# Two transformer blocks with hybrid attention, product-key experts and gated feed-forward

A Trainium2 kernel in Tile, and a series of changes to it. Each change is traced through the code, then its result is given.

The kernel streams float32 weights from DRAM through four `wr` slots, and `Stream` splits each into a high and a low float32r part so that three matmuls in `mm3` approximate a float32 product. The first block runs windowed and latent attention while `ada_rest` computes the modulation columns of `mod` alongside. It then picks 128 experts per token with `level1` and `level2`: the first 128 tokens gather expert rows by indirect DMA, and the other 384 use dense expert matmuls weighted from `ring`. The second block has windowed averages, attention and a gated feed-forward layer. Tile derives all semaphores from the tile accesses, and the pools' tags and `bufs` counts decide when a slot may be written again.

## The inputs

The reference program's inputs, by name, type and shape:

~~~text
x: float32 [1, 512, 1024]
c: float32 [1, 1024]
w_ada: float32 [1, 1024, 6144]
b_ada: float32 [1, 6144]
w_in: float32 [1, 1024, 1184]
swa_sink: float32 [1, 8]
mla_q_norm: float32 [1, 256]
w_mla_q_up: float32 [1, 256, 768]
mla_kv_norm: float32 [1, 128]
w_mla_kv_up: float32 [1, 128, 1024]
out_norm_swa: float32 [1, 512]
out_norm_mla: float32 [1, 512]
w_out: float32 [1, 1024, 1024]
w_peer_query: float32 [1, 1024, 2048]
peer_sub_keys: float32 [1, 8, 2, 128, 128]
peer_expert_u: float32 [1, 16384, 1024]
peer_expert_v: float32 [1, 16384, 1024]
final_norm: float32 [1024]
norm1_g_2: float32 [1, 1024]
w_in_2: float32 [1, 1024, 1280]
q_norm_g_2: float32 [1, 64]
k_norm_g_2: float32 [1, 64]
pool_w_2: float32 [1, 4, 128, 128]
pool_b_2: float32 [1, 4, 128]
pool_scale_2: float32 [1, 512]
w_out_2: float32 [1, 1024, 1024]
norm2_g_2: float32 [1, 1024]
w_gate_2: float32 [1, 1024, 2816]
w_up_2: float32 [1, 1024, 2816]
w_down_2: float32 [1, 2816, 1024]
~~~

## The kernel

This version passes the check below. Parts that the changes do not touch are left out, as marked.

~~~python
from contextlib import ExitStack
import numpy as np
import concourse.bass as bass
import concourse.tile as tile
from concourse import mybir
from concourse._compat import with_exitstack
FT = mybir.dt.float32
FR = mybir.dt.float32r
F16 = mybir.dt.float16
BF = mybir.dt.bfloat16
I32 = mybir.dt.int32
U32 = mybir.dt.uint32
AF = mybir.ActivationFunctionType
OP = mybir.AluOpType
AX = mybir.AxisListType
PSUM = bass.MemoryType.PSUM
P = 128
S = 512
D = 1024
NB = S // P
KD = D // P
EPS = 1e-6
NEG = -1e30
LOWEST = -3.0e38
FF = 2816
NF = FF // P
THETA = 10000.0
TD = S - P
CH = (44, 42, 42)
RING = 65
GS = 8
GU = 16
GSCALE = 4096.0
WR, WH, SD = 4, 5, 2
RB = 1
ACT_OJ = 3
SH_BUILD, SH_EARLY, SH_MID, SH_LATE = 1.0, 1.0, 3.0, 3.0
V_BADA = 0
V_QN = 48
V_KVN = 50
V_ON = 51
V_N1 = 59
V_QG = 67
V_KG = 68
V_PB = 69
V_PS = 73
V_N2 = 77
V_SINK = 85
NVEC = 93
C_ID, C_RS, C_RM, C_RA, C_BD, C_MASK = 0, 128, 256, 384, 512, 640
NCONST = 640 + 384
class Stream:
    def __init__(self, nc, pool):
        self.nc, self.pool, self.items, self.out, self.raw = nc, pool, [], {}, {}
        self.d = self.s = 0
    def add(self, key, src, dest=None, lo=None):
        self.items.append((key, src, dest, lo))
    def _load(self):
        key, src, _, _ = self.items[self.d]
        n = src.shape[1]
        raw = self.pool.tile([P, 512], FT, name=f"wr{self.d}", tag="wr", bufs=WR)
        self.nc.sync.dma_start(raw[:, :n], src)
        self.raw[self.d] = raw[:, :n]
        self.d += 1
    def _split(self):
# ... lines 66 to 71 left out
        if dest is None:
            hi = self.pool.tile([P, 512], FR, name=f"wh{i}", tag="wh", bufs=WH)[:, :n]
            lo = self.pool.tile([P, 512], FR, name=f"wl{i}", tag="wl", bufs=WH)[:, :n]
        else:
            hi, lo = dest()
        self.nc.scalar.activation(hi, raw, AF.Copy)
        (lo_eng or self.nc.vector).tensor_tensor(lo, raw, hi.bitcast(FT), op=OP.subtract)
        self.out[key] = (hi, lo)
        self.s += 1
    def fill(self):
        while self.d < min(self.s + WR, len(self.items)):
            self._load()
    def upto(self, key, ahead=SD):
        i = next(n for n, it in enumerate(self.items) if it[0] == key)
        while self.s <= min(i + ahead, len(self.items) - 1):
            if self.items[self.s][2] is not None and self.s > i:
                break
            self._split()
        self.fill()
    def get(self, key, ahead=SD):
        self.upto(key, ahead)
        return self.out.pop(key)
@with_exitstack
def body(ctx, tc, a):
    nc = tc.nc
    V, A, G, T = nc.vector, nc.scalar, nc.gpsimd, nc.tensor
    def pool(st, name, bufs=1, side="left", **kw):
        return st.enter_context(tc.tile_pool(name=name, bufs=bufs, side=side, reuse_waits="tile", **kw))
    def psum(st, name, bufs=8):
        return pool(st, name, bufs, space=PSUM)
    keep = pool(ctx, "keep")
    small = pool(ctx, "small", 4)
    wst = pool(ctx, "wst")
    xd = nc.dram_tensor("x_mid", (S, D), FT, kind="Internal").ap()
    vec = keep.tile([P, NVEC], FT, name="vec")
    con = keep.tile([P, NCONST - 384], FT, name="con")
    ident = con[:, C_ID:C_ID + P]
    mod = keep.tile([P, 48], FT, name="mod")
    ones = keep.tile([P, 1], FT, name="ones")
    V.memset(ones, 1.0)
    ws = Stream(nc, wst)
    def rstd(ss, n, inv, nm):
        t = small.tile([P, n], FT, name=f"rs_t{nm}", tag=f"rs_t{n}")
        V.tensor_scalar(t, ss, inv, EPS, op0=OP.mult, op1=OP.add)
        return rsqrt(t, n, nm)
    def rsqrt(t, n, nm):
        r = small.tile([P, n], FT, name=f"rs_r{nm}", tag=f"rs_r{n}")
        u = small.tile([P, n], FT, name=f"rs_u{nm}", tag=f"rs_u{n}")
# ... lines 120 to 126 left out
    def mm3(out, lh, ll, rh, rl, start, stop):
        T.matmul(out, lh, rh, start=start, stop=False)
        T.matmul(out, lh, rl, start=False, stop=False)
        T.matmul(out, ll, rh, start=False, stop=stop)
    def lin(pt, w, kt, o, xh, xl):
        for k in range(kt):
            wh, wl = w[k // 4]
            c = slice(k % 4 * P, (k % 4 + 1) * P)
            mm3(pt[:, o], wh[:, c], wl[:, c], xh(k), xl(k), k == 0, k == kt - 1)
    ALL = slice(0, S)
    def mod_row(ps, tag, row, c0, nm):
        for k0 in range(0, KD, 2):
            pt = ps.tile([P, 2 * P], FT, name=f"{nm}{k0}", tag=tag)
            for k in range(k0, k0 + 2):
                T.matmul(pt[:, (k - k0) * P:(k - k0 + 1) * P],
                         mod[:, c0 + k:c0 + k + 1].to_broadcast([P, P]), ident, start=True, stop=True)
            A.activation(row[:, k0 * P:(k0 + 2) * P], pt, AF.Copy)
    def transposed(pl, ps, xn, dst, gain, bias, nm, lo_eng=None, tag="ps"):
        for k0 in range(0, KD, 4):
            pt = ps.tile([P, 4, P], FT, name=f"{nm}pt{k0}", tag=tag)
            for k in range(4):
                T.transpose(pt[:, k], xn[:, (k0 + k) * P:(k0 + k + 1) * P], ident)
            t = pl.tile([P, 4, P], FT, name=f"{nm}t{k0}", tag="nt", bufs=2)
# ... lines 150 to 157 left out
            A.activation(h, t, AF.Copy)
            (lo_eng or V).tensor_tensor(l, t, h.bitcast(FT), op=OP.subtract)
    def attend(pl, ps, qf, kf, vf, pairs, scale, nm, done, mask=None, sink=None):
        units = [(j, b, e) for j in range(len(pairs)) for b in range(NB) for e in range(2)]
        st = {}
        def keys(b):
            return (max(b - 1, 0), min(b + 2, NB)) if mask is not None else (0, NB)
        def scores(u):
            j, b, e = units[u]
            h = pairs[j][e]
            k0, k1 = keys(b)
            n = (k1 - k0) * P
            sc = ps.tile([P, 512], FT, name=f"{nm}sc{u}", tag="sc", bufs=4)
# ... lines 171 to 180 left out
        def soft_max(u):
            s = st[u]
            h = pairs[units[u][0]][units[u][2]]
            mx = small.tile([P, 1], FT, name=f"{nm}mx{u}", tag="mx")
            V.tensor_reduce(mx, s["sc"][:, :s["n"]], axis=AX.X, op=OP.max)
            s["nm"] = small.tile([P, 1], FT, name=f"{nm}nm{u}", tag="nm")
# ... lines 187 to 191 left out
        def soft_exp(u):
            s = st[u]
            h = pairs[units[u][0]][units[u][2]]
            s["p"] = pl.tile([P, 512], FT, name=f"{nm}p{u}", tag="pp", bufs=5)
            s["rs"] = small.tile([P, 2], FT, name=f"{nm}rs{u}", tag="rs", bufs=6)
            A.activation(s["p"][:, :s["n"]], s["sc"][:, :s["n"]], AF.Exp, bias=s["nm"], scale=scale,
                         accum_out=s["rs"][:, 0:1])
            if sink is not None:
                A.activation(s["rs"][:, 1:2], sink[:, h:h + 1], AF.Exp, bias=s["nm"])
        def soft_norm(u):
            s = st[u]
            if sink is not None:
                V.tensor_add(s["rs"][:, 0:1], s["rs"][:, 0:1], s["rs"][:, 1:2])
            V.reciprocal(s["rs"][:, 0:1], s["rs"][:, 0:1])
            G.tensor_scalar(s["p"][:, :s["n"]], s["p"][:, :s["n"]], s["rs"][:, 0:1], None, op0=OP.mult)
        def flip(u):
            s = st[u]
            s["pt"] = ps.tile([P, 512], FT, name=f"{nm}pt{u}", tag="pt", bufs=2)
            for c in range(0, s["n"], P):
                T.transpose(s["pt"][:, c:c + P], s["p"][:, c:c + P], ident)
        def evac(u):
            s = st[u]
            s["pT"] = pl.tile([P, 512], FT, name=f"{nm}pT{u}", tag="pT", bufs=4)
            if u % 3 == 0:
                V.tensor_copy(s["pT"][:, :s["n"]], s["pt"][:, :s["n"]])
            else:
                A.activation(s["pT"][:, :s["n"]], s["pt"][:, :s["n"]], AF.Copy)
        po = {}
        def values(u):
            j, b, _ = units[u]
            if b == 0:
                po[j] = ps.tile([P, S], FT, name=f"{nm}po{j}", tag="po", bufs=2)
# ... lines 224 to 228 left out
            if b == NB - 1:
                done(j, po.pop(j))
            del st[u], st[u + 1]
        n = len(units)
        for u in range(-3, n + 2):
            if u + 3 < n:
# ... lines 235 to 247 left out
            yield
    def run(*gens):
        for g in gens:
            for _ in g:
                pass
    def rope(pl, ps, raw, rot, cos, sin, nm, rows=slice(0, P), tag="ps"):
        pr = ps.tile([P, S], FT, name=f"{nm}pr", tag=tag)
        T.matmul(pr, con[:, rot:rot + P], raw, start=True, stop=True)
        t = pl.tile([P, S], FT, name=f"{nm}rt", tag="rt", bufs=RB)
        u = pl.tile([P, S], FT, name=f"{nm}ru", tag="ru", bufs=RB)
        G.tensor_tensor(u[rows], raw[rows], cos[rows], op=OP.mult)
        V.tensor_mul(t[rows], pr[rows], sin[rows])
        V.tensor_add(t[rows], t[rows], u[rows])
        return t
# ... lines 262 to 273 left out
    def add_rows(key, src, ks):
        for k in ks:
            for n in range(2):
                cl = slice(n * 512, (n + 1) * 512)
                ws.add((key, k, n), src[k * P:(k + 1) * P, cl],
                       dest=lambda k=k, cl=cl: (wo[key, k][0][:, cl], wo[key, k][1][:, cl]))
    def rows_tiles(pl, key, ks):
        for k in ks:
            wo[key, k] = [pl.tile([P, D], FR, name=f"{key}{k}{c}") for c in "hl"]
    def take_rows(key, k):
        for n in range(2):
            ws.get((key, k, n), 0)
# ... lines 286 to 289 left out
    AHEAD = RING - CH[0]
    def add_u(b):
        for c in range(2):
            ws.add(("u", b, c), a["uT"][b][:, c * 512:(c + 1) * 512])
# ... lines 294 to 313 left out
    x = pool(rx, "x", side="right").tile([P, NB, D], FT, name="x")
    rm = ExitStack()
    mixT = pool(rm, "mixT", side="right").tile([P, 2, KD, S], FR, name="mixT")
# ... lines 317 to 321 left out
    cs = pa.tile([P, D], FT, name="cs")
    nc.scalar.dma_start(cs, a["c"].to_broadcast([P, D]))
    for b in range(NB):
        nc.sync.dma_start(x[:, b], a["x"][b * P:(b + 1) * P, :])
    nc.scalar.dma_start(vec, a["vecs"])
    nc.scalar.dma_start(con, a["consts"][:, :NCONST - 384])
    A.activation(cs, cs, AF.Silu)
    tabs = pq.tile([P, 2, S], FT, name="tabs")
    tabm = pa.tile([P, 3, S], FT, name="tabm")
    maskf = pq.tile([P, 384], FT, name="maskf")
# ... lines 332 to 334 left out
    maskb = pq.tile([P, 384], BF, name="maskb")
    identb = pq.tile([P, P], BF, name="identb")
    qs = pq.tile([P, 2, 4, S], FR, name="qs")
    ks = pq.tile([P, 2, S], FR, name="ks")
    va = pa.tile([P, NB, P], FT, name="va")
    def ada_dma(pl, m, eng, bufs):
        wa = pl.tile([P, D], FT, name=f"wa{m}", tag="wa", bufs=bufs)
        eng.dma_start(wa, a["w_adaT"][m * P:(m + 1) * P, :])
        return wa
    with ExitStack() as s1:
# ... lines 345 to 349 left out
        qa23["t"] = p0.tile([P, 2, KD, 256], FR, name="qa23")
        xnT = p0.tile([P, KD, S], FT, name="xnT")
        ss = small.tile([P, NB], FT, name="ss1", tag="ss4")
        for b in range(NB):
            sq = p0.tile([P, D], BF, name=f"sq1{b}", tag="xn", bufs=1)
# ... lines 355 to 357 left out
        for b in range(NB):
            xn = p0.tile([P, D], FT, name=f"xn{b}", tag="xn", bufs=1)
            V.tensor_scalar(xn, x[:, b], r1[:, b:b + 1], None, op0=OP.mult)
            for k0 in range(0, KD, 4):
                pt = ps.tile([P, 4, P], FT, name=f"xpt{b}_{k0}", tag="ps")
# ... lines 363 to 366 left out
        acc = [ps.tile([P, 512], FT, name=f"acc1{i}", tag="ps") for i in range(8)]
        for k in range(KD):
# ... lines 369 to 371 left out
            for m in (k, k + 8):
                w = was.pop(m)
                V.scalar_tensor_tensor(w, w, 1.0, cs, op0=OP.mult, op1=OP.mult, accum_out=mod[:, m:m + 1])
            V.tensor_add(mod[:, k:k + 9:8], mod[:, k:k + 9:8], vec[:, V_BADA + k:V_BADA + k + 9:8])
            V.tensor_scalar(mod[:, k + 8:k + 9], mod[:, k + 8:k + 9], 1.0, None, op0=OP.add)
            t = p0.tile([P, S], FT, name=f"h1{k}", tag="ht", bufs=2)
            V.tensor_scalar(t, xnT[:, k], mod[:, k + 8:k + 9], mod[:, k:k + 1], op0=OP.mult, op1=OP.add)
            A.activation(hT[:, k], t, AF.Copy)
            G.tensor_tensor(hl[:, k], t, hT[:, k].bitcast(FT), op=OP.subtract)
            w0 = ws.get(("in", k, 0), 1)
            w1 = ws.get(("in", k, 1), 1)
# ... lines 383 to 391 left out
        def raw_copy(pt, nm):
            raw = pb.tile([P, S], FT, name=nm, tag="raw", bufs=3)
            A.activation(raw, pt, AF.Copy)
            return raw
        def q_split(t, hi, lo, rows=slice(0, P)):
            A.activation(hi, t[rows], AF.Copy)
            G.tensor_tensor(lo, t[rows], hi.bitcast(FT), op=OP.subtract)
        raw_kr = raw_copy(acc[4], "rawkr")
        raw_ka = raw_copy(acc[5], "rawka")
        qa = {}
        for i in (2, 3):
            qa[i] = ps.tile([P, S], FT, name=f"qa{i}", tag="ps")
# ... lines 404 to 406 left out
            if i == 2:
                lss = small.tile([P, 2, NB], FT, name="lss", tag="lss")
                lj = pb.tile([P, 256], BF, name="lj", tag="lj", bufs=1)
# ... lines 410 to 412 left out
                lt = small.tile([P, 2, NB], FT, name="lt", tag="lt")
# ... lines 414 to 416 left out
                lat = p1.tile([P, NB, 384], FT, name="lat")
# ... lines 418 to 421 left out
        lT = p1.tile([P, 2, 3, S], FR, name="lT")
        for f in (2, 0, 1):
            pt = ps.tile([P, S], FT, name=f"lpt{f}", tag="ps")
            for b in range(NB):
                T.transpose(pt[:, b * P:(b + 1) * P], lat[:, b, f * P:(f + 1) * P], ident)
            g = vec[:, V_QN + f:V_QN + f + 1]
            A.activation(lT[:, 0, f], pt, AF.Copy, scale=g)
            V.scalar_tensor_tensor(lT[:, 1, f], pt, g, lT[:, 0, f].bitcast(FT), op0=OP.mult, op1=OP.subtract)
        s0.close()
        qm = pool(rp, "qm", side="right").tile([P, 8, S], FT, name="qm")
        vm = pool(rp, "vm", side="right").tile([P, NB, 512], FT, name="vm")
        pada = pool(rp, "pada", side="right")
        km = pool(rp, "km", side="right").tile([P, 8, S], FT, name="km")
        t = rope(pb, ps, raw_ka, C_RS, tabs[:, 0], tabs[:, 1], "ka")
        q_split(t, ks[:, 0], ks[:, 1])
        raws = {0: raw_copy(acc[6], "rawq0")}
        for i in range(4):
            if i < 3:
                raws[i + 1] = raw_copy(acc[7] if i == 0 else qa[i + 1], f"rawq{i + 1}")
            t = rope(pb, ps, raws[i], C_RS, tabs[:, 0], tabs[:, 1], f"q{i}")
            q_split(t, qs[:, 0, i], qs[:, 1, i])
            if i == 0:
                t = rope(pb, ps, raw_kr, C_RM, tabm[:, 1], tabm[:, 2], "kr", rows=slice(64, P))
                for h in range(8):
                    G.tensor_copy(km[64:, h], t[64:])
        for h in range(8):
            if h % 2 == 0:
                w = ws.get(("qup", h // 2))
            pt = ps.tile([P, S], FT, name=f"qu{h}", tag="ps")
            c = slice(h % 2 * 256, h % 2 * 256 + 256)
            lin(pt, [(w[0][:, c], w[1][:, c])], 2, ALL, lambda k: lT[:, 0, k], lambda k: lT[:, 1, k])
            V.tensor_mul(qm[:, h], pt, tabm[:, 0])
        for h in range(8):
            if h % 4 == 0:
                w = ws.get(("kup", h // 4))
            pt = ps.tile([P, S], FT, name=f"kup{h}", tag="ps")
            c = slice(h % 4 * P, (h % 4 + 1) * P)
            mm3(pt, w[0][:, c], w[1][:, c], lT[:, 0, 2], lT[:, 1, 2], True, True)
            A.activation(km[:64, h], pt[:64], AF.Copy)
        w = ws.get(("vup",))
        for b in range(NB):
            pt = ps.tile([P, 512], FT, name=f"vup{b}", tag="ps")
# ... lines 464 to 471 left out
    sums = small.tile([P, 2, NB], FT, name="sums", tag="sums")
    def attn_done(half, pc1):
        sq = pc1.tile([P, 4, S], FT, name=f"osq{half}", tag="osq")
        def done(j, po):
            f = 4 * half + j
            g = vec[:, V_ON + f:V_ON + f + 1]
            A.activation(mixT[:, 0, f], po, AF.Copy, scale=g)
            V.scalar_tensor_tensor(mixT[:, 1, f], po, g, mixT[:, 0, f].bitcast(FT), op0=OP.mult, op1=OP.subtract)
            A.activation(sq[:, j], po, AF.Square)
            if j == 3:
                pt = ps.tile([P, NB], FT, name=f"oss{half}", tag="po", bufs=2)
                for b in range(NB):
                    for i in range(4):
                        T.matmul(pt[:, b:b + 1], sq[:, i, b * P:(b + 1) * P], ones, start=i == 0, stop=i == 3)
                V.tensor_copy(sums[:, half], pt)
        return done
    def ada_rest(pl, ms, nm, bufs=2):
        prev = None
        if bufs == 1:
            for m in ms:
                w = ada_dma(pl, m, nc.gpsimd, 1)
                yield
                G.tensor_tensor(w, w, cs, op=OP.mult)
                yield
                A.activation(w, w, AF.Copy, accum_out=mod[:, m:m + 1])
                yield
            return
        for m in list(ms) + [None]:
            if m is not None:
                w = ada_dma(pl, m, nc.gpsimd, bufs)
                yield
            if prev is not None:
                G.tensor_tensor(prev[1], prev[1], cs, op=OP.mult)
                yield
                A.activation(prev[1], prev[1], AF.Copy, accum_out=mod[:, prev[0]:prev[0] + 1])
            if m is not None:
                prev = (m, w)
            yield
    def zip_run(main, side, every=1):
        n = 0
        for _ in main:
            n += 1
            if n % every == 0:
                next(side, None)
    ada = ada_rest(pada, range(16, 40), "a")
    zip_run(attend(pc, ps, lambda h: (qs[(h // 4) * 64:(h // 4) * 64 + 64, 0, h % 4],
                                      qs[(h // 4) * 64:(h // 4) * 64 + 64, 1, h % 4]),
                   lambda h: (ks[(h // 4) * 64:(h // 4) * 64 + 64, 0], ks[(h // 4) * 64:(h // 4) * 64 + 64, 1]),
                   lambda kt, h: va[:, kt, (h // 4) * 64:(h // 4) * 64 + 64],
                   [(j, j + 4) for j in range(4)], 64 ** -0.5, "sw", attn_done(0, pc1),
                   mask=(identb, maskb), sink=vec[:, V_SINK:V_SINK + 8]), ada)
    fa.close()
    rq.close()
# ... lines 525 to 529 left out
    def wo_loads():
        for k in range(4):
            for n in range(2):
                for _ in range(3):
                    yield
                ws.get(("wo", k, n), 0)
    wol = wo_loads()
    def both():
        while True:
            next(wol, None)
            next(ada, None)
            yield
    zip_run(attend(pc, ps, lambda h: (qm[:, h], None), lambda h: (km[:, h], None),
                   lambda kt, h: vm[:, kt, h * 64:(h + 1) * 64],
                   [(2 * j, 2 * j + 1) for j in range(4)], 96 ** -0.5, "ml", attn_done(1, pc1)), both())
    run(wol, ada)
    V.tensor_add(mod[:, 16:40], mod[:, 16:40], vec[:, V_BADA + 16:V_BADA + 40])
    V.tensor_scalar(mod[:, 32:40], mod[:, 32:40], 1.0, None, op0=OP.add)
    orr = rstd(sums.rearrange("p a b -> p (a b)"), 8, 1.0 / 512, "orr")
    fa.close()
    pps.close()
    rp.close()
# ... lines 552 to 555 left out
    ga = pd1.tile([P, D], FT, name="ga")
    mod_row(ps, "ps", ga, 16, "ga")
    rows_tiles(pd1, "wo", range(4, 8))
    for half in range(2):
        for b in range(NB):
# ... lines 561 to 563 left out
            for n in range(2):
                cl = slice(n * 512, (n + 1) * 512)
                pt = ps.tile([P, 512], FT, name=f"wo{half}{b}{n}", tag="ps")
# ... lines 567 to 570 left out
                t = pd.tile([P, 512], FT, name=f"wot{half}{b}{n}", tag="wot")
# ... lines 572 to 582 left out
    hD = pk.tile([P, 2, KD, TD], FR, name="hD")
    hn = pk.tile([P, D], FT, name="hn")
    gw0 = pk.tile([P, P], FT, name="gw0")
    idx = pk.tile([P, P], I32, name="idx")
    iT = pk.tile([P, 2, TD], F16, name="iT")
    iTn = pk.tile([P, TD], FT, name="iTn")
    gp = pk.tile([P, TD, 2], F16, name="gp")
    ioth = pk.tile([P, P], F16, name="ioth")
# ... lines 591 to 594 left out
    iotf = p1.tile([P, P], FT, name="iotf")
    G.iota(iotf, pattern=[[1, P]], base=0, channel_multiplier=0, allow_small_or_imprecise_dtypes=True)
    V.tensor_copy(ioth, iotf)
    h0 = p1.tile([P, 2, KD, P], FR, name="h0")
    gw = p1.tile([P, NB, P], FT, name="gw")
    ix = p1.tile([P, 2, NB, P], FT, name="ix")
    with ExitStack() as s2:
        pn = pool(s2, "pn", 2)
        for b in range(NB):
            sq = pn.tile([P, D], BF, name=f"sq2{b}", tag="sq", bufs=1)
            ss = small.tile([P, 1], FT, name=f"ss2{b}", tag="nss")
            A.activation(sq, x[:, b], AF.Square, accum_out=ss)
            r = rstd(ss, 1, 1.0 / D, f"n2{b}")
            xn = pn.tile([P, D], FT, name=f"xn2{b}", tag="xn")
            V.tensor_scalar(xn, x[:, b], r, None, op0=OP.mult)
            def dst(k0, b=b):
                if b == 0:
                    return h0[:, 0, k0:k0 + 4], h0[:, 1, k0:k0 + 4]
                c = slice((b - 1) * P, b * P)
                return hD[:, 0, k0:k0 + 4, c], hD[:, 1, k0:k0 + 4, c]
            transposed(pn, ps, xn, dst, lambda k: mod[:, 32 + k:33 + k], lambda k: mod[:, 24 + k:25 + k], f"n2{b}", G)
        ws.upto(("qy", 0, 1), 0)
        for k0 in range(0, KD, 4):
            pt = ps.tile([P, 4, P], FT, name=f"hn{k0}", tag="ps")
            t = pn.tile([P, 4, P], FT, name=f"hs{k0}", tag="hs")
# ... lines 620 to 625 left out
    ring = pool(rg, "ring", side="right").tile([P, RING, TD], FT, name="ring")
    qps = {}
    def query(m):
        w = [ws.get(("qy", m, c)) for c in range(2)]
        qps[m] = ps.tile([P, S], FT, name=f"qp{m}", tag="ps")
        lin(qps[m], w, KD, slice(0, P), lambda k: h0[:, 0, k], lambda k: h0[:, 1, k])
        lin(qps[m], w, KD, slice(P, S), lambda k: hD[:, 0, k], lambda k: hD[:, 1, k])
    def level1(m, top, tif):
        q = m % 2
        qy = pb.tile([P, S], FT, name=f"qy{m}", tag="qy")
        A.activation(qy, qps.pop(m), AF.Copy)
        if m + 1 < 16:
            query(m + 1)
        sk = pb.tile([P, P], FT, name=f"sk{m}", tag="sk")
        nc.scalar.dma_start(sk, a["subT"][:, m * P:(m + 1) * P])
        p2 = ps.tile([P, NB, P], FT, name=f"sco{m}", tag="ps")
        for b in range(NB):
            T.matmul(p2[:, b], qy[:, b * P:(b + 1) * P], sk, start=True, stop=True)
        sc = pb.tile([P, NB, P], FT, name=f"scs{m}", tag="scs", bufs=2)
        A.activation(sc, p2, AF.Copy)
        ti = pb.tile([P, NB, 16], U32, name=f"tpi{m}", tag="tpi")
        for b in range(NB):
            V.max(out=top[:, b, q, 0:8], in_=sc[:, b])
            V.max_index(out=ti[:, b, 0:8], in_max=top[:, b, q, 0:8], in_values=sc[:, b])
            V.match_replace(out=sc[:, b], in_to_replace=top[:, b, q, 0:8], in_values=sc[:, b], imm_value=LOWEST)
            V.max(out=top[:, b, q, 8:16], in_=sc[:, b])
            V.max_index(out=ti[:, b, 8:16], in_max=top[:, b, q, 8:16], in_values=sc[:, b])
        V.tensor_copy(tif[:, :, q], ti)
    def level2(h, top, tif):
        cand = pb.tile([P, NB, 80], FT, name=f"cand{h}", tag="cand")
        V.tensor_tensor(cand[:, :, 0:16], top[:, :, 0, 0:1].to_broadcast([P, NB, 16]), top[:, :, 1, :], op=OP.add)
        V.tensor_tensor(cand[:, :, 16:72].rearrange("p b (u w) -> p b u w", w=8),
                        top[:, :, 0, 1:8, None].to_broadcast([P, NB, 7, 8]),
                        top[:, :, 1, None, 0:8].to_broadcast([P, NB, 7, 8]), op=OP.add)
        V.tensor_tensor(cand[:, :, 72:80], top[:, :, 0, 8:16], top[:, :, 1, 0:1].to_broadcast([P, NB, 8]), op=OP.add)
        best = pb.tile([P, NB, 16], FT, name=f"best{h}", tag="best")
        pos = pb.tile([P, NB, 16], U32, name=f"pos{h}", tag="pos")
        for b in range(NB):
            V.max(out=best[:, b, 0:8], in_=cand[:, b])
            V.max_index(out=pos[:, b, 0:8], in_max=best[:, b, 0:8], in_values=cand[:, b])
            V.match_replace(out=cand[:, b], in_to_replace=best[:, b, 0:8], in_values=cand[:, b], imm_value=LOWEST)
            V.max(out=best[:, b, 8:16], in_=cand[:, b])
            V.max_index(out=pos[:, b, 8:16], in_max=best[:, b, 8:16], in_values=cand[:, b])
        sh = [P, NB, 16]
        pf = pb.tile(sh, FT, name=f"pf{h}", tag="pf")
        V.tensor_copy(pf, pos)
        t1 = pb.tile(sh, FT, name=f"t1{h}", tag="t1")
        V.tensor_scalar(t1, pf, 8.0, 0.0, op0=OP.subtract, op1=OP.max)
        ti = pb.tile(sh, I32, name=f"ti{h}", tag="ti")
        V.tensor_copy(ti, t1)
        V.tensor_scalar(ti, ti, 3, None, op0=OP.arith_shift_right)
        a1 = pb.tile(sh, FT, name=f"a1{h}", tag="a1")
        V.tensor_copy(a1, ti)
        V.tensor_scalar(t1, pf, 16.0, -8.0, op0=OP.is_ge, op1=OP.mult)
        V.tensor_add(t1, t1, pf)
        V.scalar_tensor_tensor(t1, a1, -8.0, t1, op0=OP.mult, op1=OP.add)
        V.tensor_scalar(pf, pf, 72.0, 0.0, op0=OP.subtract, op1=OP.max)
        V.tensor_add(a1, a1, pf)
        V.tensor_sub(t1, t1, pf)
        hs = slice(h * 16, (h + 1) * 16)
        ge = pb.tile(sh, FT, name=f"ge{h}", tag="ge")
        V.tensor_tensor(ge, best, best[:, :, 0:1].to_broadcast(sh), op=OP.subtract)
        A.activation(ge, ge, AF.Exp)
        for q, w in ((0, a1), (1, t1)):
            for k0, n in ((0, 8), (8, 16)):
                eq = pb.tile([P, NB, 8, n], FT, name=f"eq{h}_{q}_{k0}", tag="eq", bufs=3)
                V.tensor_tensor(eq, w[:, :, k0:k0 + 8, None].to_broadcast([P, NB, 8, n]),
                                iotf[:, None, None, 0:n].to_broadcast([P, NB, 8, n]), op=OP.is_equal)
                G.tensor_tensor(eq, eq, tif[:, :, q, None, 0:n].to_broadcast([P, NB, 8, n]), op=OP.mult)
                flush(2)
                eqs.append((ix[:, q, :, h * 16 + k0:h * 16 + k0 + 8], eq))
        gs = pb.tile([P, NB], FT, name=f"gs{h}", tag="gs")
        V.tensor_reduce(gs, ge, axis=AX.X, op=OP.add)
        V.reciprocal(gs, gs)
        V.tensor_tensor(gw[:, :, hs], ge, gs[:, :, None].to_broadcast(sh), op=OP.mult)
    eqs = []
    def flush(n=0):
        while len(eqs) > n:
            o, e = eqs.pop(0)
            V.tensor_reduce(o, e, axis=AX.X, op=OP.add)
    query(0)
    ada = ada_rest(pb, range(40, 48), "b", 1)
    for h in range(8):
        top = pb.tile([P, NB, 2, 16], FT, name=f"top{h}", tag="top")
        tif = pb.tile([P, NB, 2, 16], FT, name=f"tif{h}", tag="tif")
        level1(2 * h, top, tif)
        flush()
        level1(2 * h + 1, top, tif)
        level2(h, top, tif)
        for _ in range(3):
            next(ada, None)
    flush()
    run(ada)
    V.tensor_add(mod[:, 40:48], mod[:, 40:48], vec[:, V_BADA + 40:V_BADA + 48])
    V.scalar_tensor_tensor(idx, ix[:, 0, 0], 128.0, ix[:, 1, 0], op0=OP.mult, op1=OP.add)
    V.tensor_copy(gw0, gw[:, 0])
    for q in (1, 0, 2):
        pt = ps.tile([P, 512], FT, name=f"ixT{q}", tag="ps")
        for b in range(1, NB):
# ... lines 725 to 729 left out
        else:
            gt = pb.tile([P, TD], FT, name="gt", tag="qy")
            A.activation(gt, pt[:, :TD], AF.Copy, scale=GSCALE)
            V.tensor_copy(gp[:, :, 1], gt)
            V.tensor_tensor(gp[:, :, 0], gt, gp[:, :, 1], op=OP.subtract)
    s1.close()
    gp32 = gp.rearrange("p t c -> p (t c)").bitcast(FT)
# ... lines 737 to 741 left out
    act = pac.tile([P, P], FT, name="act")
    acc = pac.tile([P, D], FT, name="acc")
    vac = [ps.tile([P, 512], FT, name=f"vac{i}") for i in range(6)]
    starts = [sum(CH[:c]) for c in range(3)]
    def gate_hot(c, g, on_act):
        n, i0 = CH[c], starts[c]
        tt = slice(g * GS, (g + 1) * GS)
        oj = pg.tile([P, GS, P], F16, name=f"oj{c}_{g}", tag="oj", bufs=3)
# ... lines 750 to 756 left out
        oi = pg.tile([P, GS, 44], F16, name=f"oi{c}_{g}", tag="oi", bufs=1)
        V.tensor_tensor(oi[:, :, :n], iT[:, 0, tt, None].to_broadcast([P, GS, n]),
                        ioth[:, None, i0:i0 + n].to_broadcast([P, GS, n]), op=OP.is_equal)
        og = pg.tile([P, GS, 44], FT, name=f"og{c}_{g}", tag="og", bufs=3)
        V.tensor_tensor(og[:, :, :n], oi[:, :, :n], gp32[:, tt, None].to_broadcast([P, GS, n]), op=OP.mult)
        return c, g, oj, og
    def gate_sum(c, g, oj, og):
        n, i0 = CH[c], starts[c]
        tt = slice(g * GS, (g + 1) * GS)
        pt = ps.tile([P, GS, 44], FT, name=f"pG{c}_{g}", tag="pG")
# ... lines 767 to 776 left out
    def gate_group(c, g, on_act, lag=2):
        hot.append(gate_hot(c, g, on_act))
        if len(hot) > lag:
            gate_sum(*hot.pop(0))
    gact = {}
    def u_side(b):
        w = [ws.get(("u", b, c)) for c in range(2)]
        pa_ = ps.tile([P, TD], FT, name=f"pA{b}", tag="pA")
        lin(pa_, w, KD, slice(0, TD), lambda k: hD[:, 0, k], lambda k: hD[:, 1, k])
        gact[b] = ring[:, CH[0] + b] if b < AHEAD else pg.tile([P, TD], FT, name=f"ga{b}", tag="ga")
        A.activation(gact[b], pa_, AF.Gelu)
    def weigh(b):
        w = pg.tile([P, TD], FT, name=f"w{b}", tag="w", bufs=1)
        V.tensor_mul(w, gact.pop(b), ring[:, b % RING])
        wh = pg.tile([P, TD], FR, name=f"wwh{b}", tag="wwh")
        A.activation(wh, w, AF.Copy)
        wl = pg.tile([P, TD], FR, name=f"wwl{b}", tag="wwl")
        V.tensor_tensor(wl, w, wh.bitcast(FT), op=OP.subtract)
        return wh, wl
    def v_side(b, wh, wl):
        v = [ws.get(("v", b, n)) for n in range(2)]
        for t in range(3):
            sl = slice(t * P, (t + 1) * P)
            for n in range(2):
                mm3(vac[2 * t + n], wh[:, sl], wl[:, sl], v[n][0], v[n][1], b == 0, b == P - 1)
    units = []
    for j0 in range(0, P, GU):
        for i in range(GU):
            units.append(("u", j0 + i))
            if j0:
                units.append(("v", j0 - GU + i))
    units += [("v", j) for j in range(P - GU, P)]
    def gather(kind, j):
        r = pr.tile([P, D], FT, name=f"{kind}r{j}", tag="row")
        G.indirect_dma_start(out=r, out_offset=None, in_=a[kind],
                             in_offset=bass.IndirectOffsetOnAxis(ap=idx[:, j:j + 1], axis=0))
        if kind == "u":
            V.scalar_tensor_tensor(r, r, 1.0, hn, op0=OP.mult, op1=OP.mult, accum_out=act[:, j:j + 1])
            if j % GU == GU - 1:
                js = slice(j - GU + 1, j + 1)
                A.activation(act[:, js], act[:, js], AF.Gelu)
                V.tensor_mul(act[:, js], act[:, js], gw0[:, js])
        elif j == 0:
            V.tensor_scalar(acc, r, act[:, 0:1], None, op0=OP.mult)
        else:
            V.scalar_tensor_tensor(acc, r, act[:, j:j + 1], acc, op0=OP.mult, op1=OP.add)
    NG = TD // GS
# ... lines 824 to 833 left out
    share = [SH_BUILD if b in build else (SH_EARLY if b < AHEAD else (SH_MID if b < 64 else SH_LATE)) for b in range(P)]
    scale = len(units) / sum(share)
    due, done = 0.0, 0
    wts = weigh(0)
    for b in range(P):
# ... lines 839 to 847 left out
        v_side(b, *wts)
        if b + 1 < P:
            wts = weigh(b + 1)
        due += share[b] * scale
        while done < min(len(units), round(due)):
            gather(*units[done])
            done += 1
    while done < len(units):
        gather(*units[done])
        done += 1
    rg.close()
    rx = ExitStack()
    x = pool(rx, "x2", side="right").tile([P, NB, D], FT, name="x2")
    rm = ExitStack()
    mixT = pool(rm, "mixT2", side="right").tile([P, 2, KD, S], FR, name="mixT2")
# ... lines 863 to 865 left out
    gf = pf.tile([P, D], FT, name="gf")
# ... lines 867 to 869 left out
    fg = pf.tile([P, D], FT, name="fg")
    nc.scalar.dma_start(fg, a["final_norm"].to_broadcast([P, D]))
    for b in range(NB):
# ... lines 873 to 875 left out
        else:
            for n in range(2):
                cl = slice(n * 512, (n + 1) * 512)
                t = pf.tile([P, 512], FT, name=f"pt{b}_{n}", tag="pt", bufs=2)
                V.scalar_tensor_tensor(t, vac[2 * (b - 1) + n], 1.0 / GSCALE, gf[:, cl], op0=OP.mult, op1=OP.mult)
                V.tensor_add(x[:, b, cl], x[:, b, cl], t)
        ss = small.tile([P, 2], FT, name=f"fss{b}", tag="fss")
        sq = pf.tile([P, D], BF, name=f"fsq{b}", tag="fsq")
# ... lines 884 to 887 left out
        s2 = small.tile([P, 2], FT, name=f"fs2{b}", tag="fs2")
# ... lines 889 to 891 left out
        xn = pf.tile([P, D], FT, name=f"xn3{b}", tag="xn", bufs=2)
# ... lines 893 to 895 left out
        transposed(pf, ps, xn, lambda k0: (hT[:, k0:k0 + 4, bl], hl[:, k0:k0 + 4, bl]),
                   lambda k: vec[:, V_N1 + k:V_N1 + k + 1], None, f"n3{b}", G, tag="pA" if b % 2 else "pG")
    sp.close()
    s1.close()
# ... lines 900 to 902 left out
    tabs = pa.tile([P, 6, S], FT, name="tabs2")
    nc.scalar.dma_start(tabs, a["tabs"].rearrange("n p s -> p n s")[:, 5:11])
    pw = pa.tile([P, 4, P], FT, name="pw")
    nc.scalar.dma_start(pw, a["pool_w"].rearrange("g c d -> c g d"))
    qs = pa.tile([P, 2, 4, S], FR, name="qs2")
    ks = pa.tile([P, 2, S], FR, name="ks2")
    vn = pa.tile([P, NB, P], FT, name="vn2")
    mix2 = pa.tile([P, 2, KD, S], FR, name="mix2")
    with ExitStack() as s1:
        pb = pool(s1, "qb", 2)
        ps = psum(s1, "psq")
        def proj(ms):
            w = {m: [ws.get(("w2", m, c), 1 if len(ms) > 1 else SD) for c in range(2)] for m in ms}
            pt = {m: ps.tile([P, S], FT, name=f"w2p{m}", tag="ps") for m in ms}
            for o in ((slice(0, 256), slice(256, S)) if len(ms) > 1 else (ALL,)):
                for m in ms:
                    lin(pt[m], w[m], KD, o, lambda k: hT[:, k, o], lambda k: hl[:, k, o])
            return pt
        def qk_a(pt, gain, nm):
            raw = pb.tile([P, S], FT, name=f"{nm}raw", tag="qraw", bufs=3)
            V.tensor_copy(raw, pt)
            sq = pb.tile([P, S], FT, name=f"{nm}sq", tag="qsq")
            A.activation(sq, pt, AF.Square)
            return raw, sq
        def qk_b(raw, sq, gain, nm):
            pn = ps.tile([P, NB, 2], FT, name=f"{nm}pn", tag="ps")
            for b in range(NB):
                T.matmul(pn[:, b], sq[:, b * P:(b + 1) * P], con[:, C_BD:C_BD + P:64], start=True, stop=True)
            ss = small.tile([P, NB, 2], FT, name=f"{nm}ss", tag="qss")
            V.tensor_copy(ss, pn)
            return rstd(ss.rearrange("p b h -> p (b h)"), 8, 1.0 / 64, nm)
        def qk_c(raw, r, gain, nm):
            pb2 = ps.tile([P, NB, P], FT, name=f"{nm}pb", tag="ps")
            for b in range(NB):
                for j in range(2):
                    T.matmul(pb2[j * 64:(j + 1) * 64, b],
                             r[:, 2 * b + j:2 * b + j + 1].to_broadcast([P, 64]), ident, start=True, stop=True)
            V.scalar_tensor_tensor(raw, raw, gain, pb2.rearrange("p b t -> p (b t)"), op0=OP.mult, op1=OP.mult)
        def qk_d(raw, hi, lo, nm):
            t = rope(pb, ps, raw, C_RA, tabs[:, 0], tabs[:, 1], nm)
            A.activation(hi, t, AF.Copy)
            G.tensor_tensor(lo, t, hi.bitcast(FT), op=OP.subtract)
        def pool_a(g, pt):
            w = (2, 4, 8, 16)[g]
            pad = pb.tile([P, S + 16], FT, name=f"pad{g}", tag="pad")
# ... lines 948 to 951 left out
            while step < w:
                nx = pb.tile([P, S + 16], FT, name=f"win{g}_{step}", tag="win")
                V.tensor_tensor(nx[:, :n - step], cur[:, :n - step], cur[:, step:n], op=OP.add)
                cur, n, step = nx, n - step, step * 2
            av = pb.tile([P, S], FT, name=f"av{g}", tag="av")
# ... lines 957 to 959 left out
        def pool_b(g, av):
            py = ps.tile([P, S], FT, name=f"py{g}", tag="ps")
            T.matmul(py, pw[:, g], av, start=True, stop=True)
            V.tensor_scalar(av, py, vec[:, V_PB + g:V_PB + g + 1], vec[:, V_PS + g:V_PS + g + 1],
                            op0=OP.add, op1=OP.mult)
            A.activation(mix2[:, 0, 4 + g], av, AF.Copy)
            G.tensor_tensor(mix2[:, 1, 4 + g], av, mix2[:, 0, 4 + g].bitcast(FT), op=OP.subtract)
        kg, qg = vec[:, V_KG:V_KG + 1], vec[:, V_QG:V_QG + 1]
        todo = []
        def chain(pt, gain, hi, lo, nm):
            raw, sq = qk_a(pt, gain, nm)
            yield
            r = qk_b(raw, sq, gain, nm)
            yield
            qk_c(raw, r, gain, nm)
            yield
            qk_d(raw, hi, lo, nm)
        def vchain(pt):
            vt = pb.tile([P, S], FT, name="vt2", tag="vt", bufs=1)
            A.activation(vt, pt, AF.Copy)
            yield
            pv = ps.tile([P, 512], FT, name="pv2", tag="ps")
            for b in range(NB):
                T.transpose(pv[:, b * P:(b + 1) * P], vt[:, b * P:(b + 1) * P], ident)
            A.activation(vn, pv, AF.Copy)
        def pchain(g, pt):
            av = pool_a(g, pt)
            yield
            pool_b(g, av)
        def step():
            for g in list(todo):
                if next(g, 1) == 1:
                    todo.remove(g)
        pt = proj((4, 5))
# ... lines 994 to 1008 left out
    def done2(j, po):
        A.activation(mix2[:, 0, j], po, AF.Copy)
        V.tensor_tensor(mix2[:, 1, j], po, mix2[:, 0, j].bitcast(FT), op=OP.subtract)
    def w4_loads():
        for k in (4, 5, 6, 7):
            for n in range(2):
                for _ in range(3):
                    yield
                ws.get(("w4", k, n), 0)
    side = w4_loads()
    zip_run(attend(pc, ps, lambda h: (qs[(h // 4) * 64:(h // 4) * 64 + 64, 0, h % 4],
# ... lines 1020 to 1022 left out
                   [(j, j + 4) for j in range(4)], 64 ** -0.5, "at", done2), side)
    run(side)
    rm.close()
    s1 = ExitStack()
# ... lines 1027 to 1029 left out
    for half in (1, 0):
        if half == 0:
            pass
        for b in range(NB):
# ... lines 1034 to 1036 left out
            for n in range(2):
                cl = slice(n * 512, (n + 1) * 512)
                pt = ps.tile([P, 512], FT, name=f"w4{half}{b}{n}", tag="sc", bufs=4)
# ... lines 1040 to 1050 left out
    hq = p1.tile([P, 2, KD, S], FR, name="hq")
    hT, hl = hq[:, 0], hq[:, 1]
    fh = p1.tile([P, 2, NF, S], FR, name="fh")
    with ExitStack() as s2:
        ps = psum(s2, "psu")
        for b in range(NB):
            sq = pb.tile([P, D], BF, name=f"sq4{b}", tag="sq", bufs=1)
            ss = small.tile([P, 1], FT, name=f"ss4{b}", tag="nss")
            A.activation(sq, x[:, b], AF.Square, accum_out=ss)
            r = rstd(ss, 1, 1.0 / D, f"n4{b}")
            xn = pb.tile([P, D], FT, name=f"xn4{b}", tag="xn")
            V.tensor_scalar(xn, x[:, b], r, None, op0=OP.mult)
            bl = slice(b * P, (b + 1) * P)
            transposed(pb, ps, xn, lambda k0: (hT[:, k0:k0 + 4, bl], hl[:, k0:k0 + 4, bl]),
                       lambda k: vec[:, V_N2 + k:V_N2 + k + 1], None, f"n4{b}", G)
        def ffn_act(m, pg_, pu):
            sg = pb.tile([P, S], FT, name=f"sg{m}", tag="sg")
            A.activation(sg, pg_, AF.Silu)
            V.tensor_mul(sg, sg, pu)
            A.activation(fh[:, 0, m], sg, AF.Copy)
            V.tensor_tensor(fh[:, 1, m], sg, fh[:, 0, m].bitcast(FT), op=OP.subtract)
        prev = None
        for m in range(NF):
            keys = ("gate", "up")
            if m == 0:
                w = {c: [ws.get((c, m, i), 0) for i in range(2)] for c in keys}
                pt = {c: ps.tile([P, S], FT, name=f"{c}p{m}", tag="ps") for c in keys}
# ... lines 1078 to 1080 left out
            else:
                pt = {}
                for c in keys:
                    w = [ws.get((c, m, i)) for i in range(2)]
                    pt[c] = ps.tile([P, S], FT, name=f"{c}p{m}", tag="ps")
# ... lines 1086 to 1091 left out
    for n in range(2):
        cl = slice(n * 512, (n + 1) * 512)
        pd = [ps.tile([P, 512], FT, name=f"pd{n}_{b}", tag=f"pd{b}") for b in range(NB)]
        for k in range(NF):
            wh, wl = ws.get(("down", n, k))
            for b in range(NB):
                sl = slice(b * P, (b + 1) * P)
                mm3(pd[b], fh[:, 0, k, sl], fh[:, 1, k, sl], wh, wl, k == 0, k == NF - 1)
        for b in range(NB):
            V.tensor_add(x[:, b, cl], x[:, b, cl], pd[b])
# ... lines 1102 to 1104 left out
def _constants():
# ... lines 1106 to 1121 left out
    def table(dim):
        inv = (f(1.0) / (f(THETA) ** (np.arange(0, dim, 2, dtype=f) / f(dim)))).astype(f)
        ang = np.arange(S, dtype=f)[:, None] * inv[None, :]
        return np.cos(ang).T.astype(f), np.sin(ang).T.astype(f)
    tab = np.zeros((11, P, S), f)
    c, s = table(64)
    tab[0] = np.tile(c, (4, 1))
    tab[1] = np.tile(s, (4, 1))
    c, s = table(32)
    tab[2, :64] = 1.0
    tab[2, 64:96] = np.tile(c, (2, 1))
    tab[2, 96:112] = -s
    tab[2, 112:] = s
    tab[3, 64:] = np.tile(c, (4, 1))
    tab[4, 64:] = np.tile(s, (4, 1))
# ... lines 1137 to 1148 left out
def _pack(w):
    k, m = w.shape
    return np.ascontiguousarray(w.reshape(k // P, P, m // P, P).transpose(2, 1, 0, 3)).reshape(m // P, P, k)
def _rows(w):
    return np.ascontiguousarray(w.transpose(1, 0, 2)).reshape(P, -1)
def _cols(v):
    return np.ascontiguousarray(v.reshape(-1, P).T)
def _layout(inp):
# ... lines 1157 to 1172 left out
    vecs = np.concatenate([
        _cols(i["b_ada"][0]), _cols(i["mla_q_norm"][0]), _cols(i["mla_kv_norm"][0]),
        _cols(i["out_norm_swa"][0][order]), _cols(i["out_norm_mla"][0]), _cols(i["norm1_g_2"][0]),
        np.tile(i["q_norm_g_2"][0], 2)[:, None], np.tile(i["k_norm_g_2"][0], 2)[:, None],
# ... lines 1177 to 1190 left out
def kernel(**inputs):
# ... lines 1192 to 1195 left out
    for name, v in _layout(inputs).items():
        v = np.ascontiguousarray(v)
        arrays[f"in_{name}_dram"] = v
        args[name] = nc.dram_tensor(f"in_{name}_dram", v.shape, mybir.dt.from_np(v.dtype), kind="ExternalInput").ap()
    args["out"] = nc.dram_tensor("out_0_dram", (S, D), FT, kind="ExternalOutput").ap()
    with tile.TileContext(nc) as tc:
        body(tc, args)
    r = _run(nc, [arrays], core_ids=[0])
    return r.results[0]["out_0_dram"].reshape(1, S, D)
~~~

## The check

Each version is built for the chip and then run in the instruction-level simulator with its race detector on. The run must end, and the outputs must be finite and agree with the reference within bounds. A version can fail by a data race (a PSUM bank conflict among them), a semaphore race, a deadlock, NaN or inf, wrong values, a read of memory that it has not written, or a refusal by the build. The simulator fills memory that was never written with NaN and refuses most reads of bytes that still belong to an earlier tile. Tile gives a tile its slot at its first write; tiles of one tag take their slots in the order in which the code first writes them, while other ready work may be reordered; a deadlock over slots is found when the kernel is built.

## Change 1, to the kernel above

~~~diff
--- before.py
+++ after.py
@@ -203,7 +203,7 @@
             if sink is not None:
                 V.tensor_add(s["rs"][:, 0:1], s["rs"][:, 0:1], s["rs"][:, 1:2])
             V.reciprocal(s["rs"][:, 0:1], s["rs"][:, 0:1])
-            G.tensor_scalar(s["p"][:, :s["n"]], s["p"][:, :s["n"]], s["rs"][:, 0:1], None, op0=OP.mult)
+            G.tensor_scalar(s["p"][:, :s["n"]], s["p"][:, :s["n"]], s["rs"][:, 0:1], 0.0, op0=OP.mult, op1=OP.add)
         def flip(u):
             s = st[u]
             s["pt"] = ps.tile([P, 512], FT, name=f"{nm}pt{u}", tag="pt", bufs=2)
@@ -443,7 +443,7 @@
             if i == 0:
                 t = rope(pb, ps, raw_kr, C_RM, tabm[:, 1], tabm[:, 2], "kr", rows=slice(64, P))
                 for h in range(8):
-                    G.tensor_copy(km[64:, h], t[64:])
+                    V.tensor_copy(km[64:, h], t[64:])
         for h in range(8):
             if h % 2 == 0:
                 w = ws.get(("qup", h // 2))
@@ -513,7 +513,7 @@
             n += 1
             if n % every == 0:
                 next(side, None)
-    ada = ada_rest(pada, range(16, 40), "a")
+    ada = ada_rest(pada, range(16, 48), "a")
     zip_run(attend(pc, ps, lambda h: (qs[(h // 4) * 64:(h // 4) * 64 + 64, 0, h % 4],
                                       qs[(h // 4) * 64:(h // 4) * 64 + 64, 1, h % 4]),
                    lambda h: (ks[(h // 4) * 64:(h // 4) * 64 + 64, 0], ks[(h // 4) * 64:(h // 4) * 64 + 64, 1]),
~~~

The change gives the scaling `G.tensor_scalar` in `soft_norm` an added 0.0, moves the `km[64:, h]` copies to the vector engine, and extends the first `ada_rest` to column 48. Two things are to be checked: whether `mod[:, 40:48]` ends with one product sum and one bias per column after both `ada_rest` runs, and whether the copies read `t[64:]` before its `rt` slot is reused.

The first `ada_rest` now covers 32 columns, 16 to 47, and `run(wol, ada)` exhausts it ahead of the bias add and of `rp.close()`, which ends `pada`. The add over `mod[:, 16:40]` stops before column 40, so columns 40 to 47 hold a sum without bias. The second run multiplies the same eight weight blocks by `cs` and stores through `accum_out=mod[:, m:m + 1]`. That output replaces what was there: in the norm loop a fresh `ss` is filled the same way and read at once by `rstd`. One sum per column remains, and the add after `run(ada)` puts the bias on once.

Tag `rt` has `RB = 1` slot. The eight `V.tensor_copy` calls read the "kr" tile, and the next `rt` write is `V.tensor_mul` in `rope` for `q1`, written after them. A tile's release depends on all its accessors, so that write waits for the eight copies on whichever engine they run. They fill `km[64:, h]`, apart from the later `km[:64, h]`.

Adding 0.0 to the scaled probabilities leaves their values as they were.

Verdict: it passes the check.

Result: the version passed the check.

## Change 2, on top of change 1

~~~diff
--- before.py
+++ after.py
@@ -543,7 +543,7 @@
                    lambda kt, h: vm[:, kt, h * 64:(h + 1) * 64],
                    [(2 * j, 2 * j + 1) for j in range(4)], 96 ** -0.5, "ml", attn_done(1, pc1)), both())
     run(wol, ada)
-    V.tensor_add(mod[:, 16:40], mod[:, 16:40], vec[:, V_BADA + 16:V_BADA + 40])
+    V.tensor_add(mod[:, 16:48], mod[:, 16:48], vec[:, V_BADA + 16:V_BADA + 48])
     V.tensor_scalar(mod[:, 32:40], mod[:, 32:40], 1.0, None, op0=OP.add)
     orr = rstd(sums.rearrange("p a b -> p (a b)"), 8, 1.0 / 512, "orr")
     fa.close()
@@ -688,11 +688,11 @@
         A.activation(ge, ge, AF.Exp)
         for q, w in ((0, a1), (1, t1)):
             for k0, n in ((0, 8), (8, 16)):
+                flush(2)
                 eq = pb.tile([P, NB, 8, n], FT, name=f"eq{h}_{q}_{k0}", tag="eq", bufs=3)
                 V.tensor_tensor(eq, w[:, :, k0:k0 + 8, None].to_broadcast([P, NB, 8, n]),
                                 iotf[:, None, None, 0:n].to_broadcast([P, NB, 8, n]), op=OP.is_equal)
                 G.tensor_tensor(eq, eq, tif[:, :, q, None, 0:n].to_broadcast([P, NB, 8, n]), op=OP.mult)
-                flush(2)
                 eqs.append((ix[:, q, :, h * 16 + k0:h * 16 + k0 + 8], eq))
         gs = pb.tile([P, NB], FT, name=f"gs{h}", tag="gs")
         V.tensor_reduce(gs, ge, axis=AX.X, op=OP.add)
@@ -704,7 +704,6 @@
             o, e = eqs.pop(0)
             V.tensor_reduce(o, e, axis=AX.X, op=OP.add)
     query(0)
-    ada = ada_rest(pb, range(40, 48), "b", 1)
     for h in range(8):
         top = pb.tile([P, NB, 2, 16], FT, name=f"top{h}", tag="top")
         tif = pb.tile([P, NB, 2, 16], FT, name=f"tif{h}", tag="tif")
@@ -712,11 +711,7 @@
         flush()
         level1(2 * h + 1, top, tif)
         level2(h, top, tif)
-        for _ in range(3):
-            next(ada, None)
     flush()
-    run(ada)
-    V.tensor_add(mod[:, 40:48], mod[:, 40:48], vec[:, V_BADA + 40:V_BADA + 48])
     V.scalar_tensor_tensor(idx, ix[:, 0, 0], 128.0, ix[:, 1, 0], op0=OP.mult, op1=OP.add)
     V.tensor_copy(gw0, gw[:, 0])
     for q in (1, 0, 2):
@@ -791,8 +786,9 @@
         wh = pg.tile([P, TD], FR, name=f"wwh{b}", tag="wwh")
         A.activation(wh, w, AF.Copy)
         wl = pg.tile([P, TD], FR, name=f"wwl{b}", tag="wwl")
-        V.tensor_tensor(wl, w, wh.bitcast(FT), op=OP.subtract)
+        last["w"] = V.tensor_tensor(wl, w, wh.bitcast(FT), op=OP.subtract).ins
         return wh, wl
+    last = {}
     def v_side(b, wh, wl):
         v = [ws.get(("v", b, n)) for n in range(2)]
         for t in range(3):
@@ -850,7 +846,8 @@
             wts = weigh(b + 1)
         due += share[b] * scale
         while done < min(len(units), round(due)):
-            gather(*units[done])
+            with tc.issue_after(last["w"]):
+                gather(*units[done])
             done += 1
     while done < len(units):
         gather(*units[done])
~~~

The change drops the second `ada_rest`, widens the earlier bias add to column 48, moves `flush(2)` ahead of the `eq` tile, and wraps the loop's `gather` calls in `tc.issue_after(last["w"])`. Two things are to be checked: whether `mod[:, 40:48]` is fully written before the widened add, and whether the edges to `last["w"]` form no cycle with the waits for `row` slots.

In the version it starts from, `ada_rest(pada, range(16, 48), "a")` stores one `accum_out` column for each of 32 values of `m`, and `run(wol, ada)` drains it on the line before the add. All of `mod[:, 16:48]` is therefore written when `V.tensor_add` reads it. The later add over columns 40 to 47 goes away with the second `ada_rest`, so each column gets its bias once. The increment by 1.0 still covers only `mod[:, 32:40]`.

`last = {}` is bound before `wts = weigh(0)`, and `last["w"]` names a subtraction on the vector engine. The edges tie a gather's vector instructions, the `row` reader among them, to that earlier instruction. A later row DMA waits for such a reader to free its `row` slot. The subtraction itself needs `w`, `wh` and a `wwl` slot, which `v_side` matmuls free; none of these touches a `row` tile. Every added edge, and every slot wait named here, points back to code written earlier, so no circle forms.

With `flush(2)` first, at most two of three `eq` slots await a reduce when the next tile is written.

Verdict: it passes the check.

Result: the version passed the check.

## Change 3, to the kernel above

~~~diff
--- before.py
+++ after.py
@@ -543,7 +543,7 @@
                    lambda kt, h: vm[:, kt, h * 64:(h + 1) * 64],
                    [(2 * j, 2 * j + 1) for j in range(4)], 96 ** -0.5, "ml", attn_done(1, pc1)), both())
     run(wol, ada)
-    V.tensor_add(mod[:, 16:40], mod[:, 16:40], vec[:, V_BADA + 16:V_BADA + 40])
+    V.tensor_add(mod[:, 16:48], mod[:, 16:48], vec[:, V_BADA + 16:V_BADA + 48])
     V.tensor_scalar(mod[:, 32:40], mod[:, 32:40], 1.0, None, op0=OP.add)
     orr = rstd(sums.rearrange("p a b -> p (a b)"), 8, 1.0 / 512, "orr")
     fa.close()
~~~

The change widens the bias add that follows the second attention from columns 16 to 40 of `mod` to columns 16 to 48. Two things are to be checked: whether `mod[:, 40:48]` holds written data when the widened `V.tensor_add` reads it, and whether those columns hold the `V_BADA` bias exactly once after the later `ada_rest` and its own add.

Columns 0 to 15 of `mod` are written in the input projection, by `accum_out=mod[:, m:m + 1]` for `m in (k, k + 8)`. The first modulation run is `ada_rest(pada, range(16, 40), "a")`, which writes 24 more, up to column 39, and `run(wol, ada)` finishes it. Columns 40 to 47 belong to `ada_rest(pb, range(40, 48), "b", 1)`, created after `query(0)`, far below the add. The widened `V.tensor_add` reads 32 columns, of which only 24 have been written. Reordering cannot help: the add is the earlier reader, so the later writes of those columns must wait for it. `mod` comes from `keep`, and its last eight columns are still unwritten memory here.

The later run stores each column's product sum over whatever the add left, as `accum_out` does for the fresh `ss` in the norm loop. Its own `V.tensor_add(mod[:, 40:48], ...)` then applies the bias once.

The later run would thus overwrite the stray values. The check forbids the read itself, and it happens at the widened add.

Verdict: it reads memory that it has not written, or goes out of bounds.

Result: the version read memory that it had not written, or went out of bounds.

~~~text
RuntimeError: Attempt to read data for sbuf tensor mod_66 (id: 8) accessed memory that's partially uninitialized
~~~
